# A change to a kernel

A Trainium2 kernel in raw Bass. Each change is traced through the code before it is run; then its result is given, and at the end why.

## The inputs

From the reference program:

~~~python
D_MODEL = 1024
BATCH = 1
SEQ = 512
DEPTH = 1
CHUNK = 64
EPS = 1e-6
NEG_INF = -1e30
CONV_CH = 512
CONV_K = 31
N_Q_HEADS = 8
N_KV_HEADS = 2
HEAD_DIM = 64
Q_GROUP = N_Q_HEADS // N_KV_HEADS
ATTN_WIDTH = N_Q_HEADS * HEAD_DIM
KV_WIDTH = N_KV_HEADS * HEAD_DIM
WINDOW = 128
WINDOW_CHUNKS = WINDOW // CHUNK
BAND = WINDOW_CHUNKS * CHUNK
N_BRANCH = 2
OFF_CONV = 0
OFF_Q = OFF_CONV + 2 * CONV_CH
OFF_K = OFF_Q + ATTN_WIDTH
OFF_V = OFF_K + KV_WIDTH
OFF_GATE = OFF_V + KV_WIDTH
IN_COLS = OFF_GATE + N_BRANCH * D_MODEL
PEER_HEADS = 8
PEER_NKEYS = 128
PEER_N = PEER_NKEYS * PEER_NKEYS
PEER_QDIM = 256
PEER_HALF = PEER_QDIM // 2
PEER_TOPK = 16
PEER_BLOCK = 128
N_MOD = 6
kernel_name = "hybrid_conv_swa_peer_block"
_drawn_inputs = setup_inputs
def setup_inputs(seed: int = 0) -> dict:
    key = jax.random.key(seed)
    ks = jax.random.split(key, 24)
    f32 = jnp.float32
    nrm = lambda k, shape, sc: jax.random.normal(k, shape, f32) * sc
    return {
        "x": nrm(ks[0], (BATCH, SEQ, D_MODEL), 1.0),
        "c": nrm(ks[1], (BATCH, D_MODEL), 1.0),
        "w_ada": nrm(ks[2], (DEPTH, D_MODEL, N_MOD * D_MODEL), D_MODEL ** -0.5),
        "b_ada": nrm(ks[3], (DEPTH, N_MOD * D_MODEL), 0.02),
        "g_norm1": 1.0 + nrm(ks[4], (DEPTH, D_MODEL), 0.02),
        "w_in": nrm(ks[5], (DEPTH, D_MODEL, IN_COLS), D_MODEL ** -0.5),
        "w_dw": nrm(ks[6], (DEPTH, CONV_K, CONV_CH), CONV_K ** -0.5),
        "b_dw": nrm(ks[7], (DEPTH, CONV_CH), 0.02),
        "ln_g": 1.0 + nrm(ks[8], (DEPTH, CONV_CH), 0.02),
        "ln_b": nrm(ks[9], (DEPTH, CONV_CH), 0.02),
        "w_conv_out": nrm(ks[10], (DEPTH, CONV_CH, D_MODEL), CONV_CH ** -0.5),
        "w_attn_out": nrm(ks[11], (DEPTH, ATTN_WIDTH, D_MODEL), ATTN_WIDTH ** -0.5),
        "attn_sinks": nrm(ks[12], (DEPTH, N_Q_HEADS), 0.5),
        "w_out": nrm(ks[13], (DEPTH, D_MODEL, D_MODEL), D_MODEL ** -0.5),
        "g_norm2": 1.0 + nrm(ks[14], (DEPTH, D_MODEL), 0.02),
        "w_pq": nrm(ks[15], (DEPTH, D_MODEL, PEER_HEADS * PEER_QDIM), D_MODEL ** -0.5),
        "sub_keys": nrm(ks[16], (DEPTH, PEER_HEADS, 2, PEER_NKEYS, PEER_HALF), PEER_HALF ** -0.5),
        "peer_u": nrm(ks[17], (DEPTH, PEER_N, D_MODEL), D_MODEL ** -0.5),
        "peer_v": nrm(ks[18], (DEPTH, PEER_N, D_MODEL), PEER_TOPK ** -0.5),
        "g_final": 1.0 + nrm(ks[19], (D_MODEL,), 0.02),
    }
def setup_inputs(seed=0):
    import zlib
    import numpy as np
    out = dict(_drawn_inputs(seed))
    spreads = {}
    factors = {'b_ada': 2.745,
     'g_norm1': 5.462,
     'b_dw': 6.081,
     'ln_g': 27.589,
     'ln_b': 27.118,
     'attn_sinks': 8.0,
     'g_norm2': 16.569,
     'g_final': 7.839}
    for name, (base, spread) in spreads.items():
        noise = np.random.default_rng([zlib.crc32(name.encode()), seed]).standard_normal(out[name].shape)
        drawn = base * np.exp(spread * noise) if base else spread * noise
        out[name] = jnp.asarray(drawn.astype(out[name].dtype))
    for name, factor in factors.items():
        out[name] = (out[name] * factor).astype(out[name].dtype)
    return out
~~~

## The kernel

This version passes the check below. Parts that the changes do not touch are left out, as marked.

~~~python
import math
import numpy as np
import concourse.bass as bass
from concourse import mybir
from contextlib import ExitStack
P = 128
D = 1024
T = 512
KT = D // P
TB = T // P
CT = 4
TAPS = 31
HEADS = 8
HD = 64
PAIRS = HEADS // 2
KEYS = 256
PH = 8
NK = 128
TOPK = 16
SLOTS = PH * TOPK
# ... lines 21 to 31 stand in the diff
XT = NK
HT = 32
PIECES = DT // HT
PRING = 2
EVERY = 4
EARLY = XT // EVERY
GAP = 10
KEPT = 5
GPLACE = (6, 7, 0, 1, 2, 3, 6, 7, 2, 3)
GROUPS = DT // 4
SKIP = XTOK // 4
FIRST = SKIP // 8
BUILT = GROUPS - SKIP
BODY = 16
LATE = BODY - BODY // EVERY
# ... lines 47 to 53 stand in the diff
FRONT = 2 * P_PROJ
HIS = 3
AHEAD = 2
# ... lines 57 to 70 left out
def build(nc, stream, wada, skT, xT, cols, rows, biasd, identd, puT, pu, pv, gmat, hsave, out):
# ... lines 72 to 74 left out
    with ExitStack() as ctx:
        def sb(name, shape, dt=f32):
            return ctx.enter_context(nc.sbuf_tensor(name, shape, dt))
        def sem(name):
            return ctx.enter_context(nc.semaphore(name))
        place = ExitStack()
        place.enter_context(nc.sbuf_tensor("under_mid", [P, 16 * D], f32))
# ... lines 82 to 84 left out
        wlo = place.enter_context(nc.sbuf_tensor("wlo", [P, 4, 2, KT, P], f32r))
        place.enter_context(nc.sbuf_tensor("under_alo", [P, 4 * D], f32))
# ... lines 87 to 90 left out
        big = sb("big", [P, 22 * D])
# ... lines 92 to 95 left out
        low = sb("low", [P, 4 * D])
# ... lines 97 to 100 left out
        ident = sb("ident", [P, P])
        ones = sb("ones", [P, P])
# ... lines 103 to 109 left out
        wparts = place.enter_context(nc.sbuf_tensor("wparts", [P, 2, 2, D], f32r))
# ... lines 111 to 113 left out
        place.enter_context(nc.sbuf_tensor("under_whi3", [P, 2 * D], f32))
# ... lines 115 to 119 left out
        graw = place.enter_context(nc.sbuf_tensor("graw", [P, 2, FILLED, GRUN, HT], f32))
# ... lines 121 to 140 left out
        iotan = sb("iotan", [P, NK])
        zeros = sb("zeros", [P, P])
# ... lines 143 to 172 left out
            return ada_places[SLOT[i]]
        def ada_count(i):
            return 16 * SLOT[:i + 1].count(SLOT[i])
# ... lines 176 to 188 stand in the diff
        ccol = colv[:, 200:208]
        gfin = rowv[:, HEADS:HEADS + D]
        Q = mid[:, :]
        qh = Q[:, 0:4 * T].rearrange("p (e s t) -> p e s t", e=2, s=2)
        sc = Q[:, 4 * T:4 * T + 2 * 8 * NK].rearrange("p (e r n) -> p e r n", e=2, r=8)
        o1 = 4 * T + 2 * 8 * NK
# ... lines 195 to 206 left out
        vidx, pos, seg, low4, sh, mask, c15 = (a.bitcast(u32) for a in (vidx, pos, seg, low4, sh, mask, c15))
        diag = sq[:, :, :].rearrange("p a (q c) -> p (a q) c", c=P)
        h_tok = big[:, 14 * D:18 * D].rearrange("p (b d) -> p b d", b=TB)
# ... lines 210 to 216 stand in the diff
        piece = big[:, 2 * D:10 * D].rearrange("p (a i t) -> p a i t", a=PRING, i=NK)
        ohj = low[:, 0:2 * D].rearrange("p (s j) -> p s j", j=NK)
        ohi = low[:, 2 * D:4 * D].rearrange("p (s j) -> p s j", j=NK)
        lists = att[:, 0:3 * DT].rearrange("p (q t) -> p q t", q=3)
        ugap = [big[:, q * D:(q + 1) * D] for q in GPLACE]
        aside = att[:, 1216:1216 + (GAP - KEPT) * ET].rearrange("p (n t) -> p n t", n=GAP - KEPT)
        uraw = big[:, 0:2 * D].rearrange("p (s f) -> p s f", s=2)
# ... lines 224 to 235 stand in the diff
        gel = big[:, 21 * D:21 * D + 2 * ET].rearrange("p (s t) -> p s t", s=2)
        ps = ctx.enter_context(nc.psum_tensor("ps", [P, 8, 512], f32))
# ... lines 238 to 286 left out
        gate_in, gate_copied, list_in = sem("gate_in"), sem("gate_copied"), sem("list_in")
        xhi_ready, xlo_ready = sem("xhi_ready"), sem("xlo_ready")
        oh_ready, oh_used, g_taken = sem("oh_ready"), sem("oh_used"), sem("g_taken")
        piece_out = [sem(f"piece_out{k}") for k in range(PRING)]
        side_done, side_free = sem("side_done"), sem("side_free")
        h_saved, h_here = [sem(f"h_saved{e}") for e in range(2)], sem("h_here")
        u_here, v_here, g_here = ([sem(f"{w}_here{e}") for e in range(2)] for w in "uvg")
        ugap_here = [sem(f"ugap_here{q}") for q in range(8)]
        early_moved, ulo_early = sem("early_moved"), sem("ulo_early")
        uhi_ready, ulo_ready, vhi_ready, vlo_ready = (sem(f"{w}_ready") for w in ("uhi", "ulo", "vhi", "vlo"))
# ... lines 297 to 302 stand in the diff
        row_used = sem("row_used")
# ... lines 304 to 311 stand in the diff
            eng.wait_ge(bank_free[n % BANKS], n // BANKS + 1)
        block = ctx.enter_context(nc.Block())
        @block.sync
        def _(sp):
# ... lines 316 to 331 left out
            for i in range(2 * KT):
                load_ada(i)
                if i == 0:
                    sp.dma_start(ident[:, :], identd).then_inc(ident_here, 16)
# ... lines 336 to 346 left out
            sp.dma_start(rowv[:, :], rows).then_inc(late_here, 16)
# ... lines 348 to 371 left out
            for n in range(GAP):
# ... lines 373 to 376 left out
                sp.dma_start(ugap[n], puT[n, :, :]).then_inc(ugap_here[GPLACE[n]], 16)
# ... lines 378 to 380 left out
            for j in range(BUILT):
# ... lines 382 to 385 left out
                        load_u(n + 2, n % 2)
                if p % 8 == 7:
# ... lines 388 to 405 stand in the diff
                                     ).then_inc(v_here[e], 16)
            def load_v(g, e):
                sp.wait_ge(vlo_ready, g * BODY + 2 * e + 2)
                sp.dma_start(vraw[:, e % 2, :, :],
                             pv[bass.ds((g * BODY + 2 * e) * P, 2 * P), :].rearrange("(a p) f -> p a f", p=P)
                             ).then_inc(v_here[e % 2], 16)
            def load_g(g, q, part):
                sp.wait_ge(a_ready, g * BODY + q * GRUN)
                h = slice(4 * part, min(4 * part + 4, FILLED))
                sp.dma_start(graw[:, (q + 1) % 2, h, :, :].rearrange("p h a t -> p h (a t)"),
                             gmat[FIRST:PIECES, :, bass.ds((g * BODY + q * GRUN) * HT, GRUN * HT)][h].rearrange("h p f -> p h f")
                             ).then_inc(g_here[(q + 1) % 2], 16)
            def load_turn(g, last=False, first=False):
                i = 0
                for e in range(BODY // 2):
# ... lines 421 to 432 stand in the diff
                        load_g(g, 1, e - 2)
                    if e >= 5 and not last:
                        load_g(g, 2, e - 5)
                    for _ in range(1 if e % 2 else 2):
                        if not (last and i >= LATE - 2):
# ... lines 438 to 441 left out
            load_turn(0, first=True)
            with sp.Fori(1, TURNS - 1) as g:
# ... lines 444 to 453 stand in the diff
        def _(pool):
            nc.gpsimd.memset(ones[:, :], 1.0).then_inc(consts, 1)
            nc.gpsimd.memset(zeros[:, :], 0.0).then_inc(consts, 1)
            nc.gpsimd.memset(eps[:, :], EPS).then_inc(consts, 1)
            nc.gpsimd.memset(u[:, :, 0:TAPS - 1], 0.0).then_inc(consts, 1)
            nc.gpsimd.iota(iotan[:, :], pattern=[[1, NK]], base=0, channel_multiplier=0,
# ... lines 460 to 494 left out
            def fetch(table, places, it, r0, first=False):
                for half in range(2):
                    if not first or half:
                        pool.wait_ge(row_used, it * (2 * DOTS) + (r0 + half * DOTS - ROWBUF + 1))
# ... lines 499 to 502 left out
                    for s in range(DOTS):
                        r = half * DOTS + s
                        if s and not (first and r < ROWBUF):
                            pool.wait_ge(row_used, it * (2 * DOTS) + (r0 + r - ROWBUF + 1))
# ... lines 507 to 511 left out
            for copied, ready, count, src, dst in ((0, gate_copied, 2, gate1, act_w),
                                                   (1, idx_ready, 2, eidx1, eidx)):
                pool.wait_ge(ready, count)
                for q in range(NEXT):
                    for h in range(PH):
# ... lines 517 to 529 stand in the diff
        def _(pe):
            def bank(n):
# ... lines 532 to 560 left out
            def product(o, lhs, rhs, count=KT, begins=False, need=None):
                for k in range(count):
                    if need is not None:
                        pe.wait_ge(n_ready, need + k + 1)
                    mm = nc.tensor.matmul(o, lhs(k), rhs(k), start=(k == 0), stop=(k == count - 1))
                    if begins and k == 0:
                        mm.then_inc(pair_begun, 1)
                return mm
            def three(o, j, k, begins=False):
                hi, lo = his(j)[:, k * P:(k + 1) * P], wlo[:, j // 2 % 4, j % 2, k, :]
# ... lines 571 to 668 left out
            def attn_projection(d):
# ... lines 670 to 677 left out
                mm = product(ps[:, 4 + d % 4, :], lambda k: wring[:, p % 4, d % 2, CT + k, :], lambda k: attnT[:, k, :], CT,
                             begins=(d % 2 == 0))
# ... lines 680 to 683 left out
            nc.tensor.matmul(o, ones[:, :], rstd, start=True, stop=True).then_inc(tile_done, 1)
# ... lines 685 to 688 left out
            nc.tensor.matmul(o, ones[:, :], std, start=True, stop=True).then_inc(tile_done, 1)
            for d in range(4, KT):
                attn_projection(d)
            for d in range(KT):
# ... lines 693 to 695 left out
                mm = product(bank(N_PROJ + d), lambda k: wring[:, p % 4, d % 2, k, :], lambda k: y[:, k, :], CT,
                             begins=(d % 2 == 0))
                mm.then_inc(tile_done, 1)
            for d in range(KT):
                pe.wait_ge(wout_lo, d + 1)
                o = bank(N_WOUT + d)
                for k in range(KT):
                    if d == 0:
                        pe.wait_ge(merged_lo, k + 1)
                    hi, lo = (wparts[:, d % 2, w, k * P:(k + 1) * P] for w in range(2))
# ... lines 706 to 714 left out
            nc.tensor.matmul(bank(N_RMS2), ones[:, :], std, start=True, stop=True).then_inc(tile_done, 1)
# ... lines 716 to 723 left out
            def pq_tile(w, j):
# ... lines 725 to 729 left out
                mm = product(ps[:, n0 % BANKS, :], lambda k: wring[:, p % 4, j, k, :], lambda k: nT[:, k, :],
                             begins=j == 0, need=0 if w == j == 0 else None)
# ... lines 732 to 761 left out
            def hidden(n, e, early=False):
# ... lines 763 to 765 left out
                    pe.wait_ge(ulo_early, n - GAP + 1)
                pe.wait_ge(gel_ready, n + 1)
# ... lines 768 to 797 stand in the diff
                                              start=True, stop=True)
                    mm.then_inc(spread_done, 1)
                hidden_gap(n)
            for q, src in enumerate((gw, jsel, isel)):
                if q == 0:
                    pe.wait_ge(gate_in, 1)
                else:
                    pe.wait_ge(list_in, q)
# ... lines 806 to 814 left out
            for i in range(BUILT):
# ... lines 816 to 821 left out
                mm.then_inc(oh_used, 1)
                for n in range(GAP, EARLY):
# ... lines 824 to 863 stand in the diff
                    else:
                        output(g * BODY + d, d % 2, first and d == 0)
# ... lines 866 to 872 left out
        def _(act):
# ... lines 874 to 876 left out
            def squares(src, n0, used, count, need):
                for k in range(count):
# ... lines 879 to 881 left out
                    f(sq[:, (n0 + k) % 2, :], src(k), ACT.Square).then_inc(sq_ready, 1)
# ... lines 883 to 898 left out
            def w_round(j):
# ... lines 900 to 906 left out
                f(his(j), wring[:, p % 4, j % 2, :, :].rearrange("p k c -> p (k c)"), ACT.Copy).then_inc(whi_ready, 1)
# ... lines 908 to 921 left out
            for j in range(2 * P_GATE):
# ... lines 923 to 930 left out
                else:
# ... lines 932 to 938 left out
                    if c == 2:
                        act.wait_ge(vtok_done, 1)
                        f(vtok[:, :, :].rearrange("p b d -> p (b d)"), PT_B, ACT.Copy).then_inc(vtok_ready, 1)
                if j >= 1:
                    w_round(j + HIS)
            def att_evac(a):
# ... lines 945 to 948 left out
                f(view(ptsb[:, a % 2, :, :].rearrange("p c q -> p (c q)")), view(PT_B), ACT.Copy).then_inc(pt_ready, 1)
# ... lines 950 to 953 left out
            def gate_evac(a):
                act.wait_ge(gate_done, a + 1)
                f(gates[:, a, :], ps[:, 4 + a % 2, :], ACT.Copy).then_inc(gate_taken, 1)
# ... lines 957 to 993 left out
            for m in range(CT):
                act.wait_ge(yn_ready, m + 1)
                f(y[:, m, :], y[:, m, :], ACT.Silu, scale=ln_g[:, m:m + 1], bias=ln_b[:, m:m + 1]).then_inc(silu_ready, 1)
# ... lines 997 to 1005 left out
            for k in range(KT):
# ... lines 1007 to 1010 left out
                f(mparts[:, 0, k, :], gates[:, k, :], ACT.Copy).then_inc(merged_hi, 1)
# ... lines 1012 to 1024 left out
            for k in range(KT):
                act.wait_ge(n_ready, k + 1)
                f(xs[:, 0, k, :], nT[:, k, P + XTOK:T], ACT.Copy).then_inc(xhi_ready, 1)
            for half in range(2):
                act.wait_ge(side_done, half + 1)
                f(g2row[:, half * T:(half + 1) * T], ps[:, 6 + half, :], ACT.Copy).then_inc(side_free, 1)
# ... lines 1031 to 1037 left out
            def round_u(n, e, g):
                act.wait_ge(u_here[e], g * 16 + 16)
                act.wait_ge(u_done, n + 1)
                f(Us[:, e, 0, :], uraw[:, e, :], ACT.Copy).then_inc(uhi_ready, 1)
            def two_heads(h2, last=False):
                h = h2 * 2
                for e in range(2):
                    for half in range(2):
                        n0 = N_PQ + 2 * e + half
                        act.wait_ge(tile_done, h * 2 + n0 + 1)
                        f(qh[:, e, half, :], ps[:, n0 % BANKS, :], ACT.Copy).then_inc(bank_free[n0 % BANKS], 1)
# ... lines 1049 to 1055 left out
                    f(n_tok[:, e * T:(e + 1) * T], ps[:, 6 + e, :], ACT.Copy).then_inc(side_free, 1)
# ... lines 1057 to 1062 left out
            nc.scalar.sem_inc(gel_ready, 2)
            nc.scalar.sem_inc(uhi_ready, GAP)
            for e in range(2):
                nc.scalar.sem_inc(u_here[e], 16 * ((GAP + 1 - e) // 2))
            two_heads(PH // 2 - 1, True)
            for half in range(2):
# ... lines 1069 to 1086 stand in the diff
                    act.wait_ge(sm_in, 1)
                    f(gw[:, :, :, :], gw[:, :, :, :], ACT.Exp).then_inc(sm_exp, 1)
                if n == GAP - 1:
                    for q in (0, 2):
                        i = N_LIST + q
                        act.wait_ge(tile_done, i + 1)
                        f(lists[:, 2 - q, :], ps[:, i % BANKS, 0:DT], ACT.Copy).then_inc(bank_free[i % BANKS], 1)
                gelu_early(n)
# ... lines 1095 to 1114 stand in the diff
                    for q in range(2):
                        f(n_exts[q], spread_at[:, q, :], ACT.Copy).then_inc(ext_ready, 1)
                if j == 2:
                    act.wait_ge(gel_ready, GAP + 2)
                    f(early[:, KEPT:GAP, :], aside, ACT.Copy).then_inc(early_moved, 1)
                for n in range(GAP, EARLY):
                    if rest_after(n) == j:
                        gelu_early(n)
# ... lines 1123 to 1140 stand in the diff
                    o = g * BODY + d
                    nxt = d + 1
                    if nxt % EVERY != EVERY - 1 and not (last and nxt == BODY):
                        i = nxt - nxt // EVERY
                        round_u(g * LATE + (EARLY + i), i % 2, g * (LATE // 2) + (EARLY + i) // 2)
                    if d % EVERY != EVERY - 1:
# ... lines 1147 to 1149 left out
                        act.wait_ge(alo_ready, o + (1 + 3 - before))
                        f(gel[:, i % 2, :], ps[:, 6 + i % 2, 0:ET], ACT.Gelu).then_inc(gel_ready, 1)
                    act.wait_ge(v_here[d // 2 % 2], g * (BODY * 4) + (d // 4 + 1) * 16)
                    if last and d == BODY - 1:
                        act.wait_ge(u_done, XT + 2)
                    else:
                        act.wait_ge(v_done, o + 1)
                    f(Vl[:, 0, :] if last and d == BODY - 1 else Vs[:, d % 2, 0, :], vraw[:, d // 2 % 2, d % 2, :], ACT.Copy).then_inc(vhi_ready, 1)
                    if d % EVERY == EVERY - 1:
# ... lines 1159 to 1168 stand in the diff
            with act.Fori(0, UB // BODY) as g:
                dense_turn(g)
            dense_turn(UB // BODY, weigh=True)
# ... lines 1172 to 1179 stand in the diff
            count = [0]
            def step(ins):
                count[0] += 1
                ins.then_inc(dve_step, 1)
            def settled():
                dve.wait_ge(dve_step, count[0])
# ... lines 1186 to 1214 left out
            def n1_rest(k):
                dve.wait_ge(n1_ready, k + 1)
                v.tensor_tensor(alo[:, k, :], nT[:, k, :], ahi[:, k, :].bitcast(f32), ALU.subtract).then_inc(n1lo_ready, 1)
            def w_rest(j):
                dve.wait_ge(whi_ready, j + 1)
                v.tensor_tensor(wlo[:, j // 2 % 4, j % 2, :, :].rearrange("p k c -> p (k c)"),
                                wring[:, j // 2 % 4, j % 2, :, :].rearrange("p k c -> p (k c)"),
                                his(j).bitcast(f32), ALU.subtract).then_inc(wlo_ready, 1)
# ... lines 1223 to 1562 left out
            for half, dst in ((1, jsel), (0, isel)):
                v.tensor_reduce(dst[:, :, PH - 1, :], hot[:, half], axis=AX.X, op=ALU.add).then_inc(list_in, 1)
            dve.wait_ge(list_in, 2)
# ... lines 1566 to 1572 left out
            v.tensor_copy(act_w[:, XTOK:NROWS], gw[:, 0, :, :].rearrange("p h k -> p (h k)")).then_inc(gate_copied, 1)
            v.tensor_copy(gate1, gw[:, 1, :, :].rearrange("p h k -> p (h k)")).then_inc(gate_copied, 1)
            dve.wait_ge(tile_done, N_LIST + 2)
            v.tensor_copy(lists[:, 1, :], ps[:, (N_LIST + 1) % BANKS, 0:DT]).then_inc(bank_free[(N_LIST + 1) % BANKS], 1)
# ... lines 1577 to 1598 left out
            dve.wait_ge(g_last, 2)
# ... lines 1600 to 1603 left out
            def weigh(g, d):
                o, a = g * BODY + d, d % 2
                if d % EVERY == EVERY - 1:
                    act_t = early[:, bass.ds(g * (BODY // EVERY) + d // EVERY, 1), :].rearrange("p a t -> p (a t)")
                else:
                    i = d - d // EVERY
                    dve.wait_ge(gel_ready, g * LATE + (EARLY + i + 1 + 2))
                    act_t = gel[:, i % 2, :]
# ... lines 1612 to 1623 stand in the diff
                if r == 0:
                    dve.wait_ge(ext_ready, NEXT)
                row_wait(r)
                v.tensor_tensor_reduce(out=u_row[r % ROWBUF], in0=u_row[r % ROWBUF],
                                       in1=n_exts[r // EXT] if r < XTOK else n_tok, scale=1.0, scalar=0.0,
                                       op0=ALU.mult, op1=ALU.add, accum_out=dots[:, r:r + 1]).then_inc(row_used, 1)
            def row_weights():
                step(v.memset(acc[:, 0, :], 0.0))
                step(v.memset(acc[:, 1, :], 0.0))
                for q in range(NEXT):
                    step(v.memset(gath[q], 0.0))
                settled()
# ... lines 1636 to 1641 stand in the diff
                settled()
            def add_row(r):
                row_wait(NROWS + r)
                src, w = v_row[r % ROWBUF], act_w[:, r:r + 1]
                if r < XTOK and r % EXT == 0:
                    i = v.tensor_scalar(acc_ext[r // EXT], src, w, None, ALU.mult)
                elif r < XTOK:
                    dve.wait_ge(row_used, NROWS + r)
                    i = v.scalar_tensor_tensor(acc_ext[r // EXT], src, w, acc_ext[r // EXT], ALU.mult, ALU.add)
                else:
                    dve.wait_ge(row_used, NROWS + r - 1)
# ... lines 1653 to 1668 stand in the diff
                                       ).then_inc(y_out, 1)
            for g in range(TURNS):
                for d in range(BODY):
                    o, nxt = g * BODY + d, d + 1
                    if nxt % EVERY != EVERY - 1 and o + 1 < XT:
# ... lines 1674 to 1679 left out
                    if o == UB:
                        row_weights()
                    if UB <= o < VE:
                        for r in range(NROWS * (o - UB) // (VE - UB), NROWS * (o - UB + 1) // (VE - UB)):
                            add_row(r)
# ... lines 1685 to 1697 stand in the diff
    q = np.arange(P)[:, None] + P
    k = np.arange(KEYS)[None, :]
# ... lines 1700 to 1707 left out
def kernel(x, c, w_ada, b_ada, g_norm1, w_in, w_dw, b_dw, ln_g, ln_b, w_conv_out, w_attn_out, attn_sinks, w_out,
# ... lines 1709 to 1712 left out
    A = np.asarray
# ... lines 1714 to 1725 left out
    rows = np.broadcast_to(np.concatenate([A(attn_sinks)[0][pair], A(g_final)])[None], (P, HEADS + D))
# ... lines 1727 to 1747 left out
~~~

## The check

Each version is built for the chip and then run in the instruction-level simulator with its race detector on. The run must end, and the outputs must be finite and agree with the reference within bounds. A version can fail by a data race, a semaphore race, a deadlock, NaN or inf, wrong values, a read of memory that it has not written, or a refusal by the build. The simulator fills memory that was never written with NaN and refuses most reads of bytes that still belong to an earlier tile. The race detector takes semaphore waits and drains, with what follows from them, as order. Queue order serves between TensorE's matmuls and transposes, except in the row-tile case below; on another engine it does not order a compute instruction's write after an earlier compute instruction's read, whatever the distance. It also counts as data races, when nothing orders them, two engines on one PSUM bank and 32-partition quadrant, reads included; two matmuls from different row tiles of one tiling mode into one bank and quadrant; and two Pool instructions in which different Q7 cores both read or both write the same 16 partitions, the cores being counted from each operand's start partition. A wait on an engine's compute instruction covers its earlier compute instructions. Most reads of SBUF or PSUM bytes last written under another tensor's name are refused, padding included.

## Change 1, to the kernel above

~~~diff
--- before.py
+++ after.py
@@ -21,11 +21,11 @@
 ROWBUF = 8
 DOTS = 8
 EXT = 16
-NEXT = 3
+NEXT = 4
 XTOK = EXT * NEXT
 NROWS = XTOK + SLOTS
-UB = 60
-VE = 122
+UB = 62
+VE = 124
 EPS = 1e-6
 DB = TB - 1
 DT = DB * P
@@ -47,7 +47,8 @@
 FILLED = PIECES - FIRST
 XB = FIRST * HT
 ET = DT - XB
-DEAD = XTOK - XB
+HALF = P - XB
+ORDER = (0, 2, 1, 3)
 GRUN = 8
 TURNS = XT // BODY
 P_CONV, P_QKV, P_GATE, P_PROJ, P_WOUT, P_PQ, STREAM = 0, 4, 7, 15, 19, 23, 31
@@ -176,13 +177,13 @@
         def ada_before(i):
             return max([c for c in range(i) if SLOT[c] == SLOT[i]], default=-1)
         xs = sb("xs", [P, 2, KT, DT - XTOK], f32r)
-        As = sb("As", [P, 2, 2, DT], f32r)
+        As = sb("As", [P, 2, 2 * ET], f32r)
         nrep = [low[:, (2 + q) * D:(3 + q) * D].rearrange("p (k c) -> p k c", k=KT) for q in range(2)]
-        spread_at = big[:, 4 * D:6 * D].rearrange("p (q d) -> p q d", q=2)
+        spread_at = big[:, 8 * D:10 * D].rearrange("p (q d) -> p q d", q=2)
         Us = sb("Us", [P, 2, 2, D], f32r)
         Vs = sb("Vs", [P, 2, 2, D], f32r)
         third = sb("third", [P, D])
-        nrep.append(third[:, :].rearrange("p (k c) -> p k c", k=KT))
+        nrep += [third[:, :].rearrange("p (k c) -> p k c", k=KT), nrep[0]]
         b_ada, g1, g2 = colv[:, 0:48], colv[:, 48:56], colv[:, 56:64]
         b_dw, ln_g, ln_b = colv[:, 64:68], colv[:, 68:72], colv[:, 72:76]
         w_dw = colv[:, 76:76 + CT * TAPS].rearrange("p (m k) -> p m k", m=CT)
@@ -210,7 +211,8 @@
         n_tok = ptsb[:, :, :, :].rearrange("p a b c -> p (a b c)")
         gate1 = att[:, 10 * DT + SLOTS:10 * DT + 2 * SLOTS]
         n_two = attnT[:, :, :].rearrange("p (q a) t -> p q (a t)", q=2)
-        n_exts = [n_two[:, 0, :], n_two[:, 1, :], third[:, :]]
+        fourth = big[:, 20 * D:21 * D]
+        n_exts = [n_two[:, 0, :], n_two[:, 1, :], third[:, :], fourth]
         eidx1 = att[:, 10 * DT:10 * DT + SLOTS].bitcast(i32)
         g2row = stats[:, :]
         early = big[:, 10 * D:10 * D + EARLY * ET].rearrange("p (n t) -> p n t", n=EARLY)
@@ -224,12 +226,16 @@
         vraw = big[:, 2 * D:6 * D].rearrange("p (s a f) -> p s a f", s=2, a=2)
         row = big[:, 6 * D:10 * D].rearrange("p (s f) -> p s f", f=D)
         acc = low[:, 0:2 * D].rearrange("p (a d) -> p a d", a=2)
-        acc_ext = [low[:, 2 * D:3 * D], low[:, 3 * D:4 * D], third[:, :]]
+        acc_ext = [low[:, 2 * D:3 * D], low[:, 3 * D:4 * D], third[:, :], fourth]
         act_w = big[:, 21 * D + 2 * ET + P:21 * D + 2 * ET + P + NROWS]
-        gath = [iotan[:, :], zeros[:, :], big[:, 21 * D + 2 * ET:21 * D + 2 * ET + P]]
+        gath = [iotan[:, :], zeros[:, :], ones[:, :], big[:, 21 * D + 2 * ET:21 * D + 2 * ET + P]]
+        fold = ident[:, :]
+        unfolded = big[:, 10 * D:11 * D]
         yout = row
         Vl = Us[:, 0, :, :]
-        Al = xs[:, 0, :, :].rearrange("p k t -> p (k t)")[:, 0:2 * DT].rearrange("p (w t) -> p w t", w=2)
+        Al = xs[:, 0, :, :].rearrange("p k t -> p (k t)")[:, 0:2 * ET]
+        def a_hi(A):
+            return A[:, HALF:HALF + ET]
         gap_bank = [n if n < 2 else 6 + n % 2 for n in range(XT)]
         u_row = [row[:, q, :] for q in range(4)] + [low[:, q * D:(q + 1) * D] for q in range(4)]
         v_row = [row[:, q, :] for q in range(4)] + [big[:, (10 + q) * D:(11 + q) * D] for q in range(4)]
@@ -297,6 +303,7 @@
         u_done, v_done = sem("u_done"), sem("v_done")
         gel_ready, a_ready, ahi_ready, alo_ready = (sem(f"{w}_ready") for w in ("gel", "a", "ahi", "alo"))
         idx_ready, g2_saved = sem("idx_ready"), sem("g2_saved")
+        unfolded_ready, folded = sem("unfolded_ready"), sem("folded")
         g_last = sem("g_last")
         slot_copied, pool_turn = sem("slot_copied"), sem("pool_turn")
         row_here = [sem(f"row_here{b}") for b in range(ROWBUF)]
@@ -304,8 +311,13 @@
         gelu_ready = sem("gelu_ready")
         spread_ready, spread_done, spread_free, ext_ready, ext_here = sem("spread_ready"), sem("spread_done"), sem("spread_free"), sem("ext_ready"), sem("ext_here")
         y_sum, y_sq, y_std, y_out = sem("y_sum"), sem("y_sq"), sem("y_std"), sem("y_out")
+        def pslot(k):
+            return (k - FIRST) % PRING
         def stored(k):
-            return 16 * sum(1 for q in range(FIRST, k) if q % PRING == k % PRING)
+            return 16 * sum(1 for q in range(FIRST, k) if pslot(q) == pslot(k))
+        def all_stored(eng):
+            for k in range(PIECES, PIECES + PRING):
+                eng.wait_ge(piece_out[pslot(k)], stored(k))
         def rest_after(n):
             return (n - GAP) * BUILT // (EARLY + 1 - GAP) + 1
         def freed(eng, n):
@@ -388,18 +400,18 @@
                     k = p // 8
                     sp.wait_ge(g_taken, j + 1 + 4)
                     sp.dma_start(gmat[k:k + 1, :, :].rearrange("a p f -> (a p) f"),
-                                 piece[:, k % PRING, :, :].rearrange("p i t -> p (i t)")
-                                 ).then_inc(piece_out[k % PRING], 16)
+                                 piece[:, pslot(k), :, :].rearrange("p i t -> p (i t)")
+                                 ).then_inc(piece_out[pslot(k)], 16)
                 if p == GROUPS - 10:
-                    for k in range(PRING):
-                        sp.wait_ge(piece_out[k], stored(PIECES - PRING + k))
+                    for k in range(PIECES - PRING, PIECES):
+                        sp.wait_ge(piece_out[pslot(k)], stored(k))
                     sp.wait_ge(early_moved, 1)
                     sp.wait_ge(ext_here, 16 * 2 * PH * NEXT)
                     sp.wait_ge(g2_saved, 32)
                     sp.dma_start(graw[:, 1, 0:FILLED - 2, :, :].rearrange("p h a t -> p h (a t)"),
                                  gmat[FIRST:PIECES - 2, :, 0:GRUN * HT].rearrange("h p f -> p h f")).then_inc(g_here[1], 16)
                 if p == GROUPS - 5:
-                    sp.wait_ge(piece_out[0], stored(PIECES))
+                    sp.wait_ge(piece_out[pslot(PIECES - 2)], stored(PIECES))
                     sp.wait_ge(g_last, 1)
                     for e in range(2):
                         sp.dma_start(vraw[:, e, :, :], pv[2 * e * P:(2 * e + 2) * P, :].rearrange("(a p) f -> p a f", p=P)
@@ -421,12 +433,10 @@
                     if last and e == 7:
                         sp.wait_ge(a_ready, XT)
                         sp.dma_start(g2row, hsave[:, TB * D:(TB + 1) * D]).then_inc(h_here, 16)
-                        sp.dma_start(gfin, rows[:, HEADS:HEADS + D]).then_inc(h_here, 16)
                     if last and 2 <= e < 2 + TB:
                         sp.dma_start(h_tok[:, e - 2, :], hsave[:, (e - 2) * D:(e - 1) * D]).then_inc(h_here, 16)
                     if first and e == 2:
-                        for k in range(PRING):
-                            sp.wait_ge(piece_out[k], stored(PIECES + k))
+                        all_stored(sp)
                     if not (first and e < 2):
                         load_v(g, e)
                     if 2 <= e < 5:
@@ -444,10 +454,10 @@
                 load_turn(g)
             for e in range(2):
                 sp.wait_ge(h_saved[e], 16 * (TB + 1))
-            sp.wait_ge(alo_ready, EVERY * (-(-8 * D // DT)) + 3)
+            sp.wait_ge(alo_ready, EVERY * (-(-8 * D // ET)) + 3)
             load_turn(TURNS - 1, True)
-            for b in range(TB):
-                sp.wait_ge(y_out, b + 1)
+            for i, b in enumerate(ORDER):
+                sp.wait_ge(y_out, i + 1)
                 sp.dma_start(out[b * P:(b + 1) * P, :], yout[:, b, :]).then_inc(out_done, 16)
             sp.wait_ge(out_done, 16 * TB)
         @block.gpsimd
@@ -517,13 +527,12 @@
                         nc.gpsimd.dma_start(dst[h * EXT:(h + 1) * EXT, q * TOPK:(q + 1) * TOPK],
                                             src[q * EXT:(q + 1) * EXT, h * TOPK:(h + 1) * TOPK]).then_inc(ext_here, 16)
             pool.wait_ge(ext_here, 16 * 2 * PH * NEXT)
-            for k in range(PRING):
-                pool.wait_ge(piece_out[k], stored(PIECES + k))
+            all_stored(pool)
             pool.wait_ge(g_last, 2)
             fetch(pu, u_row, 0, 0, True)
             with pool.Fori(1, NROWS // (2 * DOTS)) as it:
                 fetch(pu, u_row, it, 0)
-            pool.wait_ge(alo_ready, EVERY * (-(-4 * D // DT)) + 3)
+            pool.wait_ge(alo_ready, EVERY * (-(-4 * D // ET)) + 3)
             with pool.Fori(0, NROWS // (2 * DOTS)) as it:
                 fetch(pv, v_row, it, NROWS)
         @block.tensor
@@ -768,30 +777,26 @@
                 for k in range(KT):
                     hi, lo = (Us[:, e, w, k * P:(k + 1) * P] for w in range(2))
                     for a, b in ((hi, 0), (hi, 1), (lo, 0)):
-                        mm = nc.tensor.matmul(ps[:, 6 + e, DEAD:ET], a, xs[:, b, k, :],
+                        mm = nc.tensor.matmul(ps[:, 6 + e, 0:ET], a, xs[:, b, k, :],
                                               start=(k == 0 and a is hi and b == 0), stop=(k == KT - 1 and a is lo))
                 mm.then_inc(u_done, 1)
             def hidden_gap(n):
                 pe.wait_ge(ugap_here[GPLACE[n]], 16 * GPLACE[:n + 1].count(GPLACE[n]))
                 pe.wait_ge(gel_ready, n + 1)
-                mm = product(ps[:, gap_bank[n], DEAD:ET], lambda k: ugap[n][:, k * P:(k + 1) * P],
+                mm = product(ps[:, gap_bank[n], 0:ET], lambda k: ugap[n][:, k * P:(k + 1) * P],
                              lambda k: nT[:, k, P + XTOK:T])
                 mm.then_inc(u_done, 1)
-            def clear(e):
-                nc.tensor.matmul(ps[:, e, 0:DEAD], zeros[:, :], ones[:, 0:DEAD], start=True, stop=True)
-            clear(0)
-            clear(1)
             for n in range(GAP - 1):
                 if n == 2:
                     pe.wait_ge(xlo_ready, KT)
                     pe.wait_ge(side_free, 2 * TB + 4)
-                    clear(6)
-                    clear(7)
                     pe.wait_ge(sc_ready, PH + 1)
-                if n in (2, 4, 6):
+                if n in (2, 4, 6, 8):
                     q = n // 2 - 1
-                    pe.wait_ge(spread_ready, NEXT)
-                    if q:
+                    pe.wait_ge(spread_ready, q + 1)
+                    if q == 3:
+                        pe.wait_ge(ext_ready, 1)
+                    elif q:
                         pe.wait_ge(spread_free, q)
                     for k in range(KT):
                         mm = nc.tensor.matmul(ps[:, 4 + k // 4, k % 4 * P:(k % 4 + 1) * P], nrep[q][:, k, :], ident[:, :],
@@ -824,40 +829,52 @@
                     if rest_after(n) == i:
                         hidden(n, n % 2, True)
             def output_block(o, b, a_parts, v_parts, last=False, opens=False):
-                hi, lo = (a_parts[:, w, b * P:(b + 1) * P] for w in range(2))
-                for a, w in ((hi, 0), (hi, 1), (lo, 0)):
+                if b == 0:
+                    both = a_parts[:, 0:P]
+                    pairs = ((both, 0), (both, 1))
+                else:
+                    hi, lo = (a_parts[:, c + b * P:c + (b + 1) * P] for c in (0, ET - HALF))
+                    pairs = ((hi, 0), (hi, 1), (lo, 0))
+                for i, (a, w) in enumerate(pairs):
                     for half in range(2):
                         mm = nc.tensor.matmul(ps[:, 2 * b + half, :], a, v_parts[:, w, half * T:(half + 1) * T],
-                                              start=(opens and a is hi and w == 0), stop=(last and a is lo))
+                                              start=(opens and i == 0), stop=(last and i == len(pairs) - 1))
+                return mm
+            def fold_halves(src, part, begins=False, ends=False):
+                for half in range(2):
+                    mm = nc.tensor.matmul(ps[:, 6 + half, :], part, src[:, half * T:(half + 1) * T],
+                                          start=begins, stop=ends)
                 return mm
             def output(o, e, opens=False):
                 pe.wait_ge(alo_ready, o + (1 + 3))
                 pe.wait_ge(vlo_ready, o + (1 + 4))
                 for b in range(DB):
-                    mm = output_block(o, b, As[:, e, :, :], Vs[:, e, :, :], False, opens)
+                    mm = output_block(o, b, As[:, e, :], Vs[:, e, :, :], False, opens)
                 mm.then_inc(v_done, 1)
             def last_two():
                 o = XT - 2
                 pe.wait_ge(alo_ready, o + (1 + 3))
                 pe.wait_ge(vlo_ready, o + (1 + 4))
                 for b in range(DB):
-                    output_block(o, b, As[:, 0, :, :], Vs[:, 0, :, :])
+                    output_block(o, b, As[:, 0, :], Vs[:, 0, :, :])
                     if b == 0:
                         pe.wait_ge(alo_ready, o + (2 + 3))
                         pe.wait_ge(vlo_ready, o + (2 + 4))
                     output_block(o + 1, b, Al, Vl, True).then_inc(v_done, 1)
+                    if b == 1:
+                        pe.wait_ge(unfolded_ready, 1)
+                        fold_halves(unfolded, fold, ends=True).then_inc(folded, 1)
             def dense_turn(g, last=False, first=False):
                 for d in range(BODY):
                     nxt = d + 1
                     if nxt % EVERY != EVERY - 1 and not (last and nxt == BODY):
                         i = nxt - nxt // EVERY
                         hidden(g * LATE + (EARLY + i), i % 2)
-                    if last and d == 2:
+                    if last and d == BODY - 2:
+                        pe.wait_ge(gel_ready, XT + 2)
                         pe.wait_ge(row_used, NROWS + XTOK)
                         for q in range(NEXT):
-                            for half in range(2):
-                                nc.tensor.matmul(ps[:, half, :], gath[q], acc_ext[q][:, half * T:(half + 1) * T],
-                                                 start=False, stop=False)
+                            fold_halves(acc_ext[q], gath[q], begins=(q == 0))
                     if last and d >= BODY - 2:
                         if d == BODY - 1:
                             last_two()
@@ -1069,18 +1086,24 @@
                 act.wait_ge(side_done, 3 + 2 * TB + half)
                 act.wait_ge(h_saved[half], 16 * (TB + 1))
                 f(n_tok[:, half * T:(half + 1) * T], ps[:, 6 + half, :], ACT.Copy).then_inc(side_free, 1)
-            for q in range(NEXT):
+            def repeat_ext(q):
                 f(nrep[q].rearrange("p k (h t) -> p k h t", h=PH),
                   nT[:, :, P + q * EXT:P + (q + 1) * EXT].unsqueeze(2).broadcast_to([P, KT, PH, EXT]), ACT.Copy
                   ).then_inc(spread_ready, 1)
+            for q in range(NEXT - 1):
+                repeat_ext(q)
             def gelu_early(n):
                 act.wait_ge(u_done, n + 1 + 2)
                 f(aside[:, n - KEPT, :] if KEPT <= n < GAP else early[:, n, :], ps[:, gap_bank[n], 0:ET], ACT.Gelu
                   ).then_inc(gel_ready, 1)
             for n in range(GAP):
-                if n in (3, 5, 7):
+                if n in (3, 5, 7, 9):
                     q = n // 2 - 1
                     act.wait_ge(spread_done, q + 1)
+                    if q == 0:
+                        repeat_ext(NEXT - 1)
+                    if q == 3:
+                        act.wait_ge(list_in, 2)
                     f(spread_at[:, q, :] if q < 2 else n_exts[q], ps[:, 4:6, :].rearrange("p a c -> p (a c)"), ACT.Copy
                       ).then_inc(spread_free if q < 2 else ext_ready, 1)
                 if n == GAP - 3:
@@ -1095,20 +1118,19 @@
                 if n + 2 >= GAP:
                     round_u(n + 2, n % 2, (n + 2) // 2)
             nc.scalar.sem_inc(g_taken, 4)
-            f(piece[:, FIRST % PRING, :, 0:DEAD], zeros[:, 0:DEAD].unsqueeze(1).broadcast_to([P, NK, DEAD]), ACT.Copy)
             for j in range(BUILT):
                 i = j + SKIP
                 c, k = j % 4, i // 8
-                if k == PRING and i % 8 == 0:
+                if k == FIRST + 1 and i % 8 == 0:
                     act.wait_ge(ext_ready, NEXT)
                 if i % 8 == 0 and k >= FIRST + PRING:
-                    act.wait_ge(piece_out[k % PRING], stored(k))
+                    act.wait_ge(piece_out[pslot(k)], stored(k))
                 act.wait_ge(oh_used, j + 1 + 12)
-                f(piece[:, k % PRING, :, i % 8 * 4:i % 8 * 4 + 4].rearrange("p i t -> p t i"),
+                f(piece[:, pslot(k), :, i % 8 * 4:i % 8 * 4 + 4].rearrange("p i t -> p t i"),
                   ps[:, c, :].rearrange("p (t i) -> p t i", t=4), ACT.Copy).then_inc(g_taken, 1)
                 if i == GROUPS - 9:
                     act.wait_ge(g_taken, j + 1 + 4)
-                    f(graw[:, 1, FILLED - 2, :, :], piece[:, (PIECES - 2) % PRING, 0:GRUN, :], ACT.Copy).then_inc(g_last, 1)
+                    f(graw[:, 1, FILLED - 2, :, :], piece[:, pslot(PIECES - 2), 0:GRUN, :], ACT.Copy).then_inc(g_last, 1)
                 if j == 3:
                     act.wait_ge(idx_ready, 2)
                     act.wait_ge(gate_copied, 2)
@@ -1123,18 +1145,16 @@
                         if n >= GAP + 1:
                             round_u(n + 1, (n + 1) % 2, (n + 1) // 2)
             act.wait_ge(g_taken, BUILT + 4)
-            for e in range(2):
-                f(As[:, e, :, 0:XB], zeros[:, 0:2 * XB].rearrange("p (w t) -> p w t", w=2), ACT.Copy)
-            f(graw[:, 1, FILLED - 1, :, :], piece[:, (PIECES - 1) % PRING, 0:GRUN, :], ACT.Copy).then_inc(g_last, 1)
+            f(graw[:, 1, FILLED - 1, :, :], piece[:, pslot(PIECES - 1), 0:GRUN, :], ACT.Copy).then_inc(g_last, 1)
             nc.scalar.sem_inc(ulo_ready, 1)
             nc.scalar.sem_inc(alo_ready, 3)
             nc.scalar.sem_inc(v_done, 2)
             nc.scalar.sem_inc(vlo_ready, 4)
             nc.scalar.sem_inc(a_ready, 8)
-            def deviation(b):
-                act.wait_ge(y_sum, b + 1)
+            def deviation(i, b):
+                act.wait_ge(y_sum, i + 1)
                 f(acc[:, 1, :], yout[:, b, :], ACT.Square, accum_out=ssum[:, b:b + 1]).then_inc(y_sq, 1)
-                act.wait_ge(y_sq, b + 1)
+                act.wait_ge(y_sq, i + 1)
                 f(sstd[:, b:b + 1], ssum[:, b:b + 1], ACT.Sqrt, bias=eps[:, 0:1], scale=1.0 / D).then_inc(y_std, 1)
             def dense_turn(g, last=False, weigh=False):
                 for d in range(BODY):
@@ -1159,10 +1179,8 @@
                         act_t = early[:, bass.ds(g * (BODY // EVERY) + d // EVERY, 1), :].rearrange("p a t -> p (a t)")
                     else:
                         act_t = gel[:, (d - d // EVERY) % 2, :]
-                    if last and d == BODY - 1:
-                        f(Al[:, :, 0:XB], ident[:, 0:2 * XB].rearrange("p (w t) -> p w t", w=2), ACT.Copy, scale=0.0)
                     act.wait_ge(a_ready, o + (1 + 8))
-                    f(Al[:, 0, XB:DT] if last and d == BODY - 1 else As[:, d % 2, 0, XB:DT], act_t, ACT.Copy).then_inc(ahi_ready, 1)
+                    f(a_hi(Al if last and d == BODY - 1 else As[:, d % 2, :]), act_t, ACT.Copy).then_inc(ahi_ready, 1)
                     if weigh and d == UB % BODY:
                         act.wait_ge(row_used, NROWS)
                         f(dots[:, :], dots[:, :], ACT.Gelu).then_inc(gelu_ready, 1)
@@ -1172,8 +1190,11 @@
             with act.Fori(UB // BODY + 1, TURNS - 1) as g:
                 dense_turn(g)
             dense_turn(TURNS - 1, True)
-            for b in range(TB):
-                deviation(b)
+            act.wait_ge(row_used, 2 * NROWS)
+            act.wait_ge(v_done, XT + 1)
+            f(unfolded, ps[:, 0:2, :].rearrange("p h d -> p (h d)"), ACT.Copy).then_inc(unfolded_ready, 1)
+            for i, b in enumerate(ORDER):
+                deviation(i, b)
         @block.vector
         def _(dve):
             v = nc.vector
@@ -1612,12 +1633,14 @@
                 dve.wait_ge(g_here[(d // GRUN + 1) % 2], g * 48 + (16 if d < GRUN else 48))
                 ga = act_t.rearrange("p (h t) -> p h t", h=FILLED)
                 v.tensor_tensor(ga, ga, graw[:, (d // GRUN + 1) % 2, :, d % GRUN, :], ALU.mult).then_inc(a_ready, 1)
-                A, V = (As[:, a, :, :], Vs[:, a, :, :]) if o < XT - 1 else (Al, Vl)
+                A, V = (As[:, a, :], Vs[:, a, :, :]) if o < XT - 1 else (Al, Vl)
                 dve.wait_ge(vhi_ready, o + 1)
                 v.tensor_tensor(V[:, 1, :], vraw[:, d // 2 % 2, d % 2, :], V[:, 0, :].bitcast(f32), ALU.subtract
                                 ).then_inc(vlo_ready, 1)
                 dve.wait_ge(ahi_ready, o + 1)
-                v.tensor_tensor(A[:, 1, XB:DT], act_t, A[:, 0, XB:DT].bitcast(f32), ALU.subtract).then_inc(alo_ready, 1)
+                hi = a_hi(A).bitcast(f32)
+                v.tensor_tensor(A[:, 0:HALF], act_t[:, 0:HALF], hi[:, 0:HALF], ALU.subtract)
+                v.tensor_tensor(A[:, HALF + ET:2 * ET], act_t[:, HALF:ET], hi[:, HALF:ET], ALU.subtract).then_inc(alo_ready, 1)
             def row_wait(r):
                 dve.wait_ge(row_here[r % ROWBUF], 16 * (r // ROWBUF + 1))
             def dot(r):
@@ -1636,6 +1659,10 @@
                 for q in range(NEXT):
                     step(v.tensor_reduce(gath[q][:, q * EXT:(q + 1) * EXT], ident[:, :].rearrange("p (h t) -> p t h", h=PH),
                                          axis=AX.X, op=ALU.add))
+                settled()
+                step(v.tensor_tensor(fold[:, XB:P], ident[:, XB:P], ident[:, 0:HALF], ALU.add))
+                settled()
+                step(v.memset(fold[:, 0:XB], 0.0))
                 dve.wait_ge(gelu_ready, 1)
                 dve.wait_ge(ext_here, 16 * 2 * PH * NEXT)
                 step(v.tensor_tensor(act_w[:, :], act_w[:, :], dots[:, :], ALU.mult))
@@ -1653,16 +1680,20 @@
                     i = v.scalar_tensor_tensor(acc[:, r % 2, :], src, w, acc[:, r % 2, :], ALU.mult, ALU.add)
                 i.then_inc(row_used, 1)
             def residual(b):
-                if b >= 1:
+                if b == 1:
+                    dve.wait_ge(folded, 1)
+                elif b > 1:
                     dve.wait_ge(v_done, XT + b)
-                src = acc[:, 0, :] if b == 0 else ps[:, 2 * b - 2:2 * b, :].rearrange("p h d -> p (h d)")
+                banks = 6 if b == 1 else 2 * b - 2
+                src = acc[:, 0, :] if b == 0 else ps[:, banks:banks + 2, :].rearrange("p h d -> p (h d)")
                 if b == 0:
                     settled()
                 step(v.tensor_tensor(yout[:, b, :], src, g2row, ALU.mult))
                 settled()
                 v.tensor_tensor(yout[:, b, :], yout[:, b, :], h_tok[:, b, :], ALU.add).then_inc(y_sum, 1)
-            def norm(b):
-                dve.wait_ge(y_std, b + 1)
+            def norm(i):
+                b = ORDER[i]
+                dve.wait_ge(y_std, i + 1)
                 step(v.reciprocal(srstd[:, b:b + 1], sstd[:, b:b + 1]))
                 settled()
                 v.scalar_tensor_tensor(yout[:, b, :], yout[:, b, :], srstd[:, b:b + 1], gfin, ALU.mult, ALU.mult
@@ -1685,13 +1716,13 @@
                     if o == XT - 3:
                         dve.wait_ge(row_used, 2 * NROWS)
                         step(v.tensor_tensor(acc[:, 0, :], acc[:, 0, :], acc[:, 1, :], ALU.add))
-                        dve.wait_ge(h_here, 16 * (TB + 2))
-            residual(0)
-            residual(1)
+                        dve.wait_ge(h_here, 16 * (TB + 1))
+            residual(ORDER[0])
+            residual(ORDER[1])
             norm(0)
-            for b in range(2, TB):
-                residual(b)
-                norm(b - 1)
+            for i in range(2, TB):
+                residual(ORDER[i])
+                norm(i - 1)
             norm(TB - 1)
 def slope_bias():
     slopes = (2.0 ** (-8.0 * np.arange(1, HEADS + 1) / HEADS)).astype(np.float32)
~~~

### Trace

1. Hunks in order.
   - Constants: NEXT 4, XTOK 64, NROWS 192, UB 62, VE 124. Hence SKIP 16, FIRST 2, XB 64, ET 320, FILLED 10, BUILT 80, HALF 64; DEAD goes, ORDER arrives.
   - Views: `As` packed to 2*ET; `spread_at` to 8D:10D; `nrep[3]` = `nrep[0]`; `fourth` = big 20D:21D; `ones` joins `gath`; `fold` over `ident`; `unfolded` at 10D; `Al` repacked.
   - Semaphores `unfolded_ready`, `folded`; helpers `pslot`, `all_stored`.
   - SP: slot names, `gfin` reload removed, thresholds by ET, output order. Pool: same thresholds.
   - PE: clears removed, fourth spread, packed block 0, sums in banks 6 and 7, fold.
   - ACT: `repeat_ext`, `list_in` wait, zero fills removed, `unfolded`. DVE: lo split in two, fold build, order of residuals.

2. Piece ring. FIRST*8 = 16 = SKIP, so every piece is filled with eight whole groups and the DEAD fill has nothing left to cover. `pslot`: piece 2 in slot 0 (2D:6D), 3 in slot 1 (6D:10D), 10 in slot 0, 11 in slot 1. At p=86 the waits are stored(10)=64 and stored(11)=64, pieces 2 to 9, which is what `gmat[FIRST:PIECES - 2` reads. At p=91 stored(12)=80 frees slot 0, with `g_last` for the ACT copy, before vraw (2D:6D). `all_stored` gives 80 and 80, ten pieces. The counts agree.

3. Slot 0 is now the first slot filled; do ugap reads at 2D:4D (n=8, 9) remain? `gelu_early(9)` waits for u_done 12, so hidden_gap(9) has finished before ACT reaches j=0. Closed by that wait.

4. `spread_at` at 8D:10D lies in slot 1. ACT copies it out at j=3; slot 1 is first written at j=8 (i=24, k=3=FIRST+1), after `act.wait_ge(ext_ready, NEXT)`. ext_ready counts q=2, q=3 and two copies: 4. No printed view holds 8D:10D during the gap; GPLACE names only 0–3, 6, 7.

5. Fourth spread. PE n=2,4,6,8 gives q=0..3, waiting spread_ready 1..4. `repeat_ext(3)` rewrites nrep[0] at ACT n=3 after spread_done 1, so the q=0 reader is done. Banks 4 and 5: q=1 waits spread_free 1, q=2 waits spread_free 2, q=3 waits ext_ready 1 (the q=2 evacuation at ACT n=7). ACT n=9 waits spread_done 4. Could the loop lock? PE n=8 needs ACT n=7, which needs PE n=6; that chain advances. The later ohi writes over low 2D need `lists`, whose matmuls follow spread 3 on PE.

6. `list_in` 2 before writing `fourth`: could ACT hold up DVE? ACT at n=9 already had to see the third list tile, which PE makes only after list_in 2; the sm_exp that DVE needs comes at n=7. No new cycle in the printed lines. `early` is 32*320 = 10240 = 10D, so it ends at 20D exactly and `fourth` is clear of it. Where `hot` lies is left out.

7. Removed clears. `ps[:, 6 + e, 0:ET]` takes 320 columns from xs (DT-XTOK = 320), and the gap form takes nT 192:512, also 320. Gelu reads 0:ET, all written. The waits around the clears at n=2 stay.

8. Packed A. hi is at 64:384, lo at 0:64 and 384:640; all 640 columns are written, so the zero fills are unneeded. Block 0 takes 0:128: rows 0–63 are lo, 64–127 hi of tokens 64–127, times V hi and lo. Block 1: hi 128:256, lo 384:512. Block 2: hi 256:384, lo 512:640. Right. The first DVE lo instruction carries no increment; the second's alo_ready covers it. As reuse: ACT vhi waits v_done o+1, so output o-2 is finished before ahi. `Al` fits in xs (2560 columns), after u_done XT+2.

9. Banks 6 and 7 at d=14. gel_ready reaches 2+32+96 = 130 = XT+2, after ACT's last read of these banks, so the start=True write meets no reader. The last hidden is issued at d=13 (nxt=14). Can ACT gel(14) need output(14)? Its alo wait concerns earlier slots, whose outputs PE has issued. It advances.

10. fold. Reductions reading `ident` settle; then column 64+j becomes e_j + e_(64+j); settle; then 0:64 is cleared. PE's read follows unfolded_ready, which follows row_used 384 from later DVE work. `ones` as `gath[2]` is memset long after PE's statistics. fold.T @ unfolded sums the lo and hi rows into 64–127, and `gath` puts tokens 0–63 in rows 0–63. Both groups are fp32.

11. Tail counts. v_done starts at 2 and gets 126 outputs: 128. last_two gives 129, 130, 131. ACT reads banks 0 and 1 after 129; PE then writes 2–5 and 6–7 only. `unfolded` over v_row[4] follows row_used 384. residual(2) waits 130 for banks 2–3, residual(1) waits folded, residual(3) waits 131. ORDER is the same on DVE, ACT and SP, and y_sum, y_sq, y_std step by i+1. PE waits for unfolded_ready while ACT depends only on v_done 129 and rows ending at o=123, so there is no cycle.

12. Regions over early. v_row to 14D: ceil(4096/320)=13, alo 55, last early index 12 at o=51. h_tok to 18D: 26, alo 107, index 25 at o=103. `gath[3]` is 21D+640:768, act_w 768:960, inside 22D. NROWS/16 = 12 trips. `fourth` as acc: the gelu_ready chain waits row_used NROWS, so the dots' reads precede the overwrite.

13. UB%BODY = 14 in turn 3 on ACT, matching `o == UB` on DVE. The place of weigh(62) relative to row_weights is left out, but the order of calls is unchanged.

14. `gfin` reload removed; h_here is now 16+64 = 80 = 16*(TB+1). Is gfin stale? `sp.dma_start(rowv[:, :], rows)` loaded it, and no printed line writes rowv again. A hidden alias would give wrong values or a refused read; the printed lines show none.

15. Weighing: no fault follows from printed lines. The riskiest new access is the fold through banks 6, 7 and `unfolded`, closed by `pe.wait_ge(gel_ready, XT + 2)` and `act.wait_ge(v_done, XT + 1)`. What remains is hidden aliasing of gfin or of big 8D:10D and 20D:21D. The forecast is a pass.

Verdict before the run: it passes the check (chance of passing: 73 in 100).

### Result

The version passed the check.

## Why change 1 passed

A near version failed with a data race:

~~~text
RaceCondition: Single-core race (core 0)
WRITE(big) without proper synchronization with prior op WRITE(big) which is Activation instruction #444, but this WRITE is only synchronized with Activation instructions through #443. The current op is SDMA packets on HWDGE queue of SP (qSPDynamicHW) engines 0,1,2,3,4,5,6,7,8,9,10,11,12,13,14,15 (#129 on engine 0).
Prior Instruction I-7024 : ACT Activation wait:S[oh_used]>=85 out=[dt.float32@big_set+2048:[[22528, 128], [1, 4], [32, 128]]] in=[dt.float32@ps_set:[[4096, 128], [1, 512]], 0, 1, 0] func=ActivationFunctionType.Copy  update:S[g_taken]++1
[cut]
~~~

From that version to this one:

~~~diff
--- before.py
+++ after.py
@@ -180,5 +180,5 @@
         As = sb("As", [P, 2, 2 * ET], f32r)
         nrep = [low[:, (2 + q) * D:(3 + q) * D].rearrange("p (k c) -> p k c", k=KT) for q in range(2)]
-        spread_at = big[:, 4 * D:6 * D].rearrange("p (q d) -> p q d", q=2)
+        spread_at = big[:, 8 * D:10 * D].rearrange("p (q d) -> p q d", q=2)
         Us = sb("Us", [P, 2, 2, D], f32r)
         Vs = sb("Vs", [P, 2, 2, D], f32r)
@@ -313,5 +313,5 @@
         y_sum, y_sq, y_std, y_out = sem("y_sum"), sem("y_sq"), sem("y_std"), sem("y_out")
         def pslot(k):
-            return (k - FIRST + 1) % PRING
+            return (k - FIRST) % PRING
         def stored(k):
             return 16 * sum(1 for q in range(FIRST, k) if pslot(q) == pslot(k))
~~~

The place most easily broken is which ring slot is empty when `vraw` (big 2D:6D, exactly slot 0) is first loaded. At `p == GROUPS - 5` SP waits `piece_out[pslot(PIECES - 2)]` and `g_last` 1. With `(k - FIRST) % PRING` and FIRST 2, piece 10 lies in slot 0, so 80 means that slot's five stores have landed, while piece 11 fills slot 1 (6D:10D), outside `vraw`.

The near version's `(k - FIRST + 1) % PRING` put piece 10 in slot 1 and piece 11 in slot 0. The same waits then proved the wrong slot empty. Its message agrees: `oh_used` >= 85 gives j = 72, i = 88, the first group of piece 11, written at `big_set+2048`, which is 2D. Order through #443 is likely the `g_last` copy at `i == GROUPS - 9`. The SP write is likely the `vraw` load; the message does not name it.

Flipping the slot makes piece 2 fill slot 0 from j = 0, so `spread_at`, read at j = 3, had to leave 4D:6D. At 8D:10D it is guarded by `act.wait_ge(ext_ready, NEXT)` at `k == FIRST + 1`. Leaving it behind was not run.

The deciding rule comes from the code and the message: before a DMA overwrites bytes that another engine wrote, the issuing engine's waits must cover the last writer of those bytes.

On a chip. No chip run of this version is shown, and a pass in the simulator leaves that open.

The trace in hindsight. The forecast was right. Step 2 decided it: it placed pieces 10 and 11 in slots 0 and 1 and closed `vraw` with stored(12) = 80 and `g_last`, which is exactly the near version's fault. Step 4 added the `spread_at` side. The slot counts 64, 64, 80 and 80, `gel_ready` 130, `v_done` 128 to 131, and the thresholds 55 and 107 all recount correctly. Steps 4, 6, 13 and 14 leaned partly on left-out lines: other views of big, where `hot` lies, the place of weigh(62), and a hidden alias of gfin. The pass settles gfin and the aliasing as far as the simulator sees.

To carry over. When a ring's first index or slot formula changes, work out which slot the last pieces land in, and check that the slot a later buffer reuses is the one its waits prove drained. Check too that the last use of any scratch view inside the ring is still proved finished before its slot is first filled.
